# A change to a kernel

A Trainium2 kernel in raw Bass. Each change is traced through the code before it is run; then its result is given, and at the end why.

## The inputs

From the reference program:

~~~python
D_MODEL = 1024
BATCH = 1
SEQ = 256
DEPTH = 2
CHUNK = 64
Q_BLOCK = 128
HEAD_DIM = 64
ROPE_DIM = HEAD_DIM // 4
ROPE_THETA = 500000.0
RMS_EPS = 1e-6
A_HEADS = D_MODEL // (2 * HEAD_DIM)
A_WIDTH = A_HEADS * HEAD_DIM
B_HEADS = D_MODEL // (4 * HEAD_DIM)
B_QK_WIDTH = B_HEADS * 2 * HEAD_DIM
B_VDIM = 2 * HEAD_DIM
B_WIDTH = B_HEADS * B_VDIM
C_WIDTH = D_MODEL // 2
CONV_W = 3
D_HEADS = D_MODEL // (2 * HEAD_DIM)
D_WIDTH = D_HEADS * HEAD_DIM
D_LEFT_CHUNKS = 8
D_BAND = (D_LEFT_CHUNKS + 1) * CHUNK
REL_CLIP = 128
X_HEADS = 4
X_HEAD_DIM = D_MODEL // X_HEADS
N_MEM = 256
D_FF = 2816
N_EVEN = (DEPTH + 1) // 2
N_ODD = DEPTH // 2
EVEN_SIZES = (A_WIDTH, A_WIDTH, A_WIDTH, A_HEADS, B_QK_WIDTH, B_QK_WIDTH, B_WIDTH)
ODD_SIZES = (C_WIDTH, C_WIDTH, C_WIDTH, D_WIDTH, D_WIDTH, D_WIDTH)
EVEN_IN = 3 * A_WIDTH + A_HEADS + 2 * B_QK_WIDTH + B_WIDTH
ODD_IN = 3 * C_WIDTH + 3 * D_WIDTH
EVEN_MIX = A_WIDTH + B_WIDTH
ODD_MIX = C_WIDTH + D_WIDTH
RET_HEADS = 4
def setup_inputs(seed=0):
    out = dict(first_inputs(seed))
    for name, value in second_inputs(seed + 1).items():
        if name != "x":
            out[name + "_2"] = value
    return out
def setup_inputs(seed=0):
    import zlib
    import numpy as np
    out = dict(_drawn_inputs(seed))
    spreads = {}
    factors = {'odd_qk_gains': 8.0,
     'x_qk_gains': 4.244,
     'gla_b_a_2': 17.194,
     'ffn_post_norm_2': 2.785,
     'ffn_pre_norm_2': 3.062,
     'gla_w_a2_2': 2.703,
     'mix_norm_2': 2.764}
    for name, (base, spread) in spreads.items():
        noise = np.random.default_rng([zlib.crc32(name.encode()), seed]).standard_normal(out[name].shape)
        drawn = base * np.exp(spread * noise) if base else spread * noise
        out[name] = jnp.asarray(drawn.astype(out[name].dtype))
    for name, factor in factors.items():
        out[name] = (out[name] * factor).astype(out[name].dtype)
    return out
~~~

## The kernel

This version passes the check below. Parts that the changes do not touch are left out, as marked.

~~~python
from collections import namedtuple
from contextlib import ExitStack
import numpy as np
import concourse.bass as bass
from concourse import mybir
F32 = mybir.dt.float32
F32R = mybir.dt.float32r
I32 = mybir.dt.int32
ALU = mybir.AluOpType
ACT = mybir.ActivationFunctionType
AX = mybir.AxisListType
P = 128
T = 256
D = 1024
KB = D // P
FF = 2816
HB = FF // P
CW = 256
# ... lines 19 to 21 left out
GATE, UP, OTHER = range(3)
RING = 4
BANKS = 4
class Stages:
    pass
# ... lines 27 to 33 stand in the diff
        self.gen = 0
        self.fill = 0
        self.head = 0
        self.rot = 0
        self.att = 0
        self.pv = 0
        self.group = 0
        self.conv = 0
# ... lines 42 to 47 stand in the diff
    at, n = {}, 0
    for name, width in ([(f"ln{l}{j}", 8) for l in range(2) for j in range(5)]
                        + [("pre0", 8), ("pre1", 8), ("mix0", 8), ("mix1", 8), ("post0", 8), ("post1", 8), ("final", 8)]
                        + [("even", 4), ("odd", 2), ("subln", 1), ("x0", 4), ("x1", 4), ("conv", 12),
                           ("ba", 4), ("fb", 1)]):
        at[name] = n
        n += width
    return at, n
def plan_stream(io):
    loads, units, outs, lin = [], [], [], {}
    slot, holder = 0, [None] * RING
    def add(name, chunks, rows, mode, src, need, frees=lambda c: OTHER, width=CW, row0=0):
        nonlocal slot
        u0, o0, halves = len(units), len(outs), width // P
        for c, (w, col) in enumerate(chunks):
            if mode == "T" and slot % 2:
                slot = (slot + 1) % RING
            for k0 in range(row0, rows, 8):
                nk = min(8, rows - k0)
                loads.append((w[k0 * P:(k0 + nk) * P, col:col + width].rearrange("(k p) n -> p k n", p=P), nk, width))
                for half in range(halves):
                    out = o0 + halves * c + half
                    first, last = k0 == row0, k0 + nk == rows
                    if last:
                        outs.append((len(units), frees(c)))
                    i = len(units)
                    units.append(Unit(len(loads) - 1, half, k0, nk, first, last, out, mode, src,
                                      need if src != "hid" else HB * need + k0 + nk, slot, holder[slot],
                                      i + 2 if mode == "T" and half == 0 else i + 1))
                    holder[slot] = units[-1].held
                    slot = (slot + 1) % RING
        lin[name] = Linear(u0, len(units), o0, len(outs))
    def cols(w, c0, n):
        return [(w, c0 + c) for c in range(0, n, CW)]
    gen, fill = 0, 0
# ... lines 83 to 90 left out
    for n in range(2):
# ... lines 92 to 95 left out
        if n == 0:
            w, wo = io["even_w_in"][0], io["even_w_out"][0]
            project(w, ("aq", 0, 512), ("ak", 512, 512), ("av", 1024, 512))
            add("af", [(w, 1536)], KB, "F", "hn", gen, width=P)
            add("memk0", cols(kv, 0, D), KB, "F", "mn", fill)
            project(w, ("bq", 1544, 512), ("bk", 2056, 512), ("bv", 2568, 512))
        else:
            w, wo = io["odd_w_in"][0], io["odd_w_out"][0]
            project(w, ("dq", 1536, 512), ("dk", 2048, 512), ("dv", 2560, 512))
            add("memk1", cols(kv, 0, D), KB, "F", "mn", fill)
# ... lines 106 to 112 stand in the diff
        add(f"xo{n}a", cols(io["x_w_o"][n], 0, D), KB // 2, "F", "mn", fill)
        add(f"xo{n}b", cols(io["x_w_o"][n], 0, D), KB, "F", "mn", fill, row0=KB // 2)
        fill += 1
        ffn(2 * n + 1, fused(io["ffn2_w_in"][n]), io["ffn2_w_out"][n])
    for n in range(2):
# ... lines 118 to 120 left out
        if n == 0:
            w, wo = io["ab_w_in_2"][0], io["ab_w_out_2"][0]
            project(w, *((name, 512 * i, 512) for i, name in enumerate(("rq", "rk", "rv", "rg", "eq", "ek", "ev"))))
        else:
            w, wo = io["gla_w_in_2"][0], io["gla_w_out_2"][0]
# ... lines 126 to 132 stand in the diff
def build(nc, io, out):
    loads, units, outs, lin = plan_stream(io)
    GC, NG = gain_columns()
    freed, count = [], [0, 0, 0]
    for _, kind in outs:
        count[kind] += 1
# ... lines 139 to 145 left out
    with ExitStack() as ctx:
        def sb(name, shape, dt=F32):
            return ctx.enter_context(nc.sbuf_tensor(name, shape, dt))
        def sem(name):
            return ctx.enter_context(nc.semaphore(name))
# ... lines 151 to 160 left out
        t1 = sb("t1", [P, KB, T])
        t2 = sb("t2", [P, KB, T])
        keep = sb("keep", [P, 16, T])
        prob = sb("prob", [P, 3, 2, T])
# ... lines 165 to 176 left out
        work = sb("work", [P, 2 * HB, T])
        ident, ones, ones64, perm_rope, perm_ret = (mats[:, i, :] for i in range(5))
# ... lines 179 to 182 left out
        wide = ctx.enter_context(nc.psum_tensor("wide", [P, 4, 512], F32))
        raw_in = [sem(f"raw_in{i}") for i in range(RING)]
        w_hi_ready, w_lo_ready, unit_done = sem("w_hi_ready"), sem("w_lo_ready"), sem("unit_done")
        gate_evac, out_evac = sem("gate_evac"), sem("out_evac")
        hn_hi_ready, hn_lo_ready = sem("hn_hi_ready"), sem("hn_lo_ready")
        mn_hi_ready, mn_lo_ready = sem("mn_hi_ready"), sem("mn_lo_ready")
        silu_done, hid_mul, hid_hi_ready, hid_lo_ready = sem("silu_done"), sem("hid_mul"), sem("hid_hi_ready"), sem("hid_lo_ready")
        squares_added = sem("squares_added")
        squares, sums_done, std_done, normed = sem("squares"), sem("sums_done"), sem("std_done"), sem("normed")
        const_in, mats_in, mem_in, x_in = sem("const_in"), sem("mats_in"), sem("mem_in"), sem("x_in")
        dve_chain, act_chain, pool_chain = sem("dve_chain"), sem("act_chain"), sem("pool_chain")
        head_sq, head_sums, head_std, head_normed = sem("head_sq"), sem("head_sums"), sem("head_std"), sem("head_normed")
        rot_done, rot_added = sem("rot_done"), sem("rot_added")
        scores, biased, expd, probs, turned, turned_copied = (
            sem("scores"), sem("biased"), sem("expd"), sem("probs"), sem("turned"), sem("turned_copied"))
        attended, att_out = sem("attended"), sem("att_out")
        masks_in, pos_in, lam_in, wa_in, tables_in = (
            sem("masks_in"), sem("pos_in"), sem("lam_in"), sem("wa_in"), sem("tables_in"))
        gate_step = sem("gate_step")
        rope_step = sem("rope_step")
        lam_step = sem("lam_step")
        conv_done = sem("conv_done")
        ret_s, ret_p, ret_o, ret_copied = sem("ret_s"), sem("ret_p"), sem("ret_o"), sem("ret_copied")
# ... lines 206 to 211 stand in the diff
        band_in, band_turned, band_masked = sem("band_in"), sem("band_turned"), sem("band_masked")
        memk_out = work[:, 0:8, :]
        memv = work[:, 8:16, :].rearrange("p b t -> p (b t)").rearrange("p (i n) -> p i n", i=2)
        cat = keep[:, 0:8, :]
        def vals(a, nb):
            return work[:, a:a + nb, :].rearrange("p b t -> p (b t)").rearrange("p (i n) -> p i n", i=2)
# ... lines 218 to 223 left out
        causal, chunked = keep[:, 8:10, :], keep[:, 10:12, :]
        rope_c, rope_s = keep[:, 12:13, :], keep[:, 13:14, :]
        dil_bias = work[:, 4:6, :]
# ... lines 227 to 233 left out
        def half(a, h):
# ... lines 235 to 247 left out
        def order(s):
            c = Counts()
            def span(*names):
                return [i for name in names for i in range(lin[name].u0, lin[name].u1)]
            def project(*names):
                s.project(span(*names))
            def rms(gain=None):
                s.rms(c.norm, gain is not None and wants_column[c.gen - 1])
                c.norm += 1
            def residual(name, scale, gain):
                s.residual(c, name, scale, None if gain is None else GC[gain])
                c.gen += 1
# ... lines 260 to 266 stand in the diff
                c.pv += len(pvs)
                c.group += sum(1 for _, _, out in pvs if out)
            def mean(nb, per, gate, before=()):
                s.mean_norm(c, nb, per, gate, before)
                c.mean += 1
                c.meanb += nb
            def split_cat(a, b):
                s.cat_split(c, range(a, b))
            def rotate(src, perm, cs, sn, between=()):
                s.rotate(c, src, perm, cs, sn, between)
                c.rot += 4
# ... lines 278 to 280 left out
            for n in range(2):
# ... lines 282 to 284 left out
                c.fill += 1
                residual(f"down{2 * n}", 0.5, f"ln{n}1")
                rms("x")
                memk = span(f"memk{n}")
# ... lines 289 to 308 stand in the diff
                c.fill += 1
                residual(f"mixout{n}", 1.0, f"ln{n}2")
                s.cross_keys(c, n)
                rms("x")
                s.cross_attend(c, n, span(f"xq{n}"), span(f"xo{n}a"))
# ... lines 314 to 318 left out
            for n in range(2):
# ... lines 320 to 323 left out
                if n == 0:
                    project("rq", "rk")
                    rotate(work[:, 16:24, :], perm_ret, ret_c, ret_sn, span("rv"))
                    s.retention(span("rg"))
                    mean(4, 1, work[:, 24:28, :], span("eq"))
# ... lines 329 to 335 stand in the diff
                    s.gla_scores(span("gv"))
                    gr = span("gr")
                    s.gla_outputs(gr[0:4])
                    mean(8, 2, work[:, 24:32, :], gr[4:8])
                    split_cat(0, 8)
# ... lines 341 to 352 left out
        def wait_free(eng, o):
            if o >= BANKS:
                kind, n = freed[o - BANKS]
                eng.wait_ge((gate_evac, hid_mul, out_evac)[kind], n)
# ... lines 357 to 363 left out
        def next_of(weave, done, step, steps):
            n = len(weave) * (step + 1) // steps
            return n + 1 if n < len(weave) and units[weave[n]].mode == "T" and units[weave[n]].half else n
# ... lines 367 to 375 left out
        rsum = small[:, 22:28].rearrange("p (s q) -> p s q", s=3)
        rinv = small[:, 28:34].rearrange("p (s q) -> p s q", s=3)
        rinv_lam = small[:, 34:36]
        key_sq, key_sum, key_rstd = work[:, 24:32, :], work[:, 32:36, :], work[:, 36:40, :]
# ... lines 380 to 385 stand in the diff
        block = ctx.enter_context(nc.Block())
        @block.sync
        def _(sp):
            sp.dma_start(gains[:, :], io["gains"]).then_inc(const_in, 16)
            sp.dma_start(x[:, :, :], io["x"].rearrange("(k p) t -> p k t", p=P)).then_inc(x_in, 16)
            for r, (src, nk, width) in enumerate(loads):
                if r == 1:
                    sp.dma_start(mats[:, :, :], io["mats"]).then_inc(mats_in, 16)
                    sp.dma_start(colc[:, :], io["cols"]).then_inc(mats_in, 16)
                if r >= RING:
                    sp.wait_ge(w_lo_ready, last_of_load[r - RING] + 1)
                sp.dma_start(raw[:, r % RING, 0:nk, 0:width], src).then_inc(raw_in[r % RING], 16)
            for k in range(0, KB, 2):
                sp.wait_ge(normed, KB * MEM_NORMS + k + 2)
                sp.dma_start(out.rearrange("(k p) t -> p k t", p=P)[:, k:k + 2, :], t1[:, k:k + 2, :]).then_inc(final_out, 16)
            sp.wait_ge(final_out, 16 * KB // 2)
        @block.tensor
        def _(pe):
            s = Stages()
            state = Progress()
            def unit(i):
# ... lines 407 to 416 left out
                fresh = u.src != "hid" and (i == 0 or units[i - 1][8:10] + (units[i - 1].k0,) != u[8:10] + (u.k0,))
# ... lines 418 to 430 left out
                else:
# ... lines 432 to 434 left out
                    pair, t = u.slot - u.half, u.half
                    pe.wait_ge(w_hi_ready, i - u.half + 2)
                    pe.wait_ge(w_lo_ready, i - u.half + 2)
# ... lines 438 to 443 left out
                        mm = nc.tensor.matmul(bank, al, wh, start=False, stop=j == u.nk - 1)
                mm.then_inc(unit_done, 1)
                if state.sums is not None and u.src == "hn" and i >= BANKS - 1:
# ... lines 447 to 452 stand in the diff
            def sum_squares():
                i, column = state.sums
                state.sums = None
                pe.wait_ge(squares_added, 7 * (i + 1))
                mm = nc.tensor.matmul(wide[:, 0, 0:T], ones, t1[:, 0, :], start=True, stop=True)
# ... lines 458 to 470 left out
            def ffn_up(f, n, c, gain):
                l = lin[f"up{f}"]
                for j, i in enumerate(range(l.u0, l.u1)):
                    unit(i)
                    if n is not None and j == 11:
                        pe.wait_ge(squares_added, 7 * (c.norm + 1))
                        nc.tensor.matmul(wide[:, 1, 0:T], ones, t1[:, 0, :], start=True, stop=True).then_inc(sums_done, 1)
            def head_norm(c, src, nb, per, gain, before, after):
                take(before)
                pe.wait_ge(head_sq, c.head + 1)
# ... lines 481 to 486 left out
            def rotate(c, src, perm, cs, sn, between):
                if c.rot == 0:
                    pe.wait_ge(head_normed, c.head)
                else:
# ... lines 491 to 497 stand in the diff
                take(between)
            def attend(c, items, pvs, scale, between, final):
# ... lines 500 to 515 stand in the diff
                            o = wide[:, i % 2, T * t:T * t + T]
                            for e in range(len(q)):
                                mm = nc.tensor.matmul(o, q[e][:, P * t:P * t + P], k[e],
                                                      start=e == 0, stop=e == len(q) - 1 and gate is None)
                            if gate is not None:
# ... lines 521 to 524 left out
                    if i - 2 in pv_of:
                        n = pv_of[i - 2]
                        pe.wait_ge(probs, c.att + i - 1)
# ... lines 528 to 535 left out
                    if i - 3 in pv_of:
                        n = pv_of[i - 3]
                        pe.wait_ge(turned_copied, c.pv + n + 1)
                        if fresh and group:
                            pe.wait_ge(att_out, group)
                        for v, e, p0 in pvs[n][1]:
                            m = v.shape[2]
                            for kt in range(2):
                                mm = nc.tensor.matmul(wide[p0:p0 + m, 3, T * e:T * e + T], v[:, kt, :], probT[:, n % 2, kt, :],
                                                      start=kt == 0, stop=kt == 1)
# ... lines 546 to 554 stand in the diff
                    for b in range(2):
                        mm = nc.tensor.matmul(wide[:, 2 + b, :], ones, key_sum[:, 2 * b:2 * b + 2, :].rearrange("p b t -> p (b t)"),
                                              start=True, stop=True)
                    mm.then_inc(keys_sums, 1)
                def score(h):
# ... lines 560 to 562 left out
                    if h >= 2:
                        pe.wait_ge(biased, c.att + h - 1)
# ... lines 565 to 572 left out
                    if h >= 2:
                        pe.wait_ge(att_out, c.group + h - 1)
# ... lines 575 to 579 left out
                def turn(h):
                    pe.wait_ge(probs, c.att + h + 1)
# ... lines 582 to 588 left out
                def weigh(h):
                    pe.wait_ge(turned_copied, c.pv + h + 1)
                    pe.wait_ge(query_std, 4 * n + min(h + 2, 4))
                    if h:
                        pe.wait_ge(att_out, c.group + h)
# ... lines 594 to 621 left out
            def band_bias(c):
                pe.wait_ge(band_in, 16 * 9)
                pe.wait_ge(head_std, c.head)
                for h in range(8):
                    if h >= 4:
                        pe.wait_ge(band_masked, h - 3)
                    nc.tensor.matmul(wide[:, h % 4, :], reverse, band(h).rearrange("p q k -> p (q k)"), start=True, stop=True)\
# ... lines 629 to 639 stand in the diff
                            mm = nc.tensor.matmul(wide[:, h % 2, T * kt:T * kt + T], work[:, 20 + h, P * kt:P * kt + P],
                                                  work[:, 16 + h, :], start=True, stop=True)
                        mm.then_inc(ret_s, 1)
                    if h:
# ... lines 644 to 650 left out
                    upto = next_of(between, taken, h, 5)
                    take(between[taken:upto])
                    taken = upto
            def mean_norm(c, nb, per, gate, before):
                for step in range(2):
# ... lines 656 to 661 left out
                    src = cat if step == 0 else t1
# ... lines 663 to 726 left out
        def _(act):
            s = Stages()
            state = Progress()
            def link(ins):
                state.chain += 1
                ins.then_inc(act_chain, 1)
                act.wait_ge(act_chain, state.chain)
            def split_after(i):
                while state.split < len(units) and (units[state.split].free or 0) <= i + 1:
                    n, u = state.split, units[state.split]
                    act.wait_ge(raw_in[u.raw % RING], 16 * (u.raw // RING + 1))
                    if u.free is not None:
                        act.wait_ge(unit_done, u.free)
                    nc.scalar.activation(w_hi[:, u.slot, 0:u.nk, :], raw[:, u.raw % RING, 0:u.nk, P * u.half:P * u.half + P],
                                         ACT.Copy).then_inc(w_hi_ready, 1)
# ... lines 742 to 747 stand in the diff
            def logs():
                nc.scalar.preload_act_table_set("natural_log_exp_and_others")
            def rsqrt(out, mean_scale, sums, between):
                link(nc.scalar.activation(between, sums, ACT.Ln, scale=mean_scale, bias=eps_col))
                return nc.scalar.activation(out, between, ACT.Exp, scale=-0.5)
# ... lines 753 to 758 left out
            def square(k):
                nc.scalar.activation(t1[:, k, :], x[:, k, :], ACT.Square).then_inc(squares, 1)
            def first_fill(gain):
# ... lines 762 to 770 left out
                nc.scalar.activation(rope_s, hidf[:, 0:1, :], ACT.Sin).then_inc(rope_step, 1)
                nc.scalar.activation(hidf[:, 1:2, :], hidf[:, 0:1, :], ACT.Sin, scale=0.5).then_inc(rope_step, 1)
            def rms(i, column):
# ... lines 774 to 777 left out
                rsqrt(rstd[:, 0, :], 1.0 / D, wide[:, 0, 0:T], rstd[:, 1, :]).then_inc(std_done, 1)
# ... lines 779 to 793 left out
            def ffn_up(f, n, c, gain):
# ... lines 795 to 797 left out
                for ch in range(FF // CW):
# ... lines 799 to 807 left out
                    if n is not None and ch == 1:
                        act.wait_ge(mem_in, 16 * (n + 1))
                        for k in range(8):
                            nc.scalar.activation(t1[:, k, :], keep[:, k, :], ACT.Square).then_inc(squares, 1)
                    if n is not None and ch == 3:
                        act.wait_ge(sums_done, c.norm + 1)
                        rsqrt(t2[:, 0, :], 1.0 / D, wide[:, 1, 0:T], t2[:, 1, :]).then_inc(std_done, 1)
                        if c.fill:
                            act.wait_ge(unit_done, last_reader["mn", c.fill - 1] + 1)
                        for k in range(8):
                            act.wait_ge(normed, 8 * n + k + 1)
                            nc.scalar.activation(mn_hi[:, k, :], t1[:, k, :], ACT.Copy).then_inc(mn_hi_ready, 1)
            def cat_split(c, blocks):
                if c.group:
                    act.wait_ge(att_out, c.group)
                act.wait_ge(head_normed, c.head)
                if c.conv:
                    act.wait_ge(conv_done, 4 * c.conv)
                act.wait_ge(unit_done, last_reader["mn", c.fill - 1] + 1)
                for k in blocks:
                    if c.mean:
                        act.wait_ge(mean_normed, c.meanb - len(blocks) + k + 1)
                    cat_split_blocks([k])
            def cat_split_blocks(blocks):
                for k in blocks:
                    nc.scalar.activation(mn_hi[:, k, :], cat[:, k, :], ACT.Copy).then_inc(mn_hi_ready, 1)
            def head_norm(c, src, nb, per, gain, before, after):
                act.wait_ge(out_evac, state.evac)
                act.wait_ge(gate_step, 4)
                if c.group:
                    act.wait_ge(att_out, c.group)
                if c.head:
                    act.wait_ge(head_normed, c.head)
                nc.scalar.activation(t1[:, 0:nb, :], src, ACT.Square).then_inc(head_sq, 1)
                take(before)
                logs()
                act.wait_ge(head_sums, c.head + 1)
                o, i = t2[:, 0:nb, :].rearrange("p (b a) t -> p b (a t)", a=2), wide[:, 0:nb // 2, :]
# ... lines 846 to 855 stand in the diff
                        for qt in range(2):
                            p = prob[:, g % 3, qt, :]
                            e = nc.scalar.activation(p, p, ACT.Exp, bias=nmax[:, g % 3, qt:qt + 1],
                                                     accum_out=rsum[:, g % 3, qt:qt + 1])
                        e.then_inc(expd, 1)
                    if i - 2 in pv_of:
# ... lines 862 to 865 left out
                        nc.scalar.activation(probT[:, n % 2, :, :], wide[:, 2, :].rearrange("p (k q) -> p k q", k=2),
                                             ACT.Copy).then_inc(turned_copied, 1)
                    if final and i - 3 in pv_of and pvs[pv_of[i - 3]][2]:
# ... lines 869 to 877 stand in the diff
                def square_query(h):
                    act.wait_ge(out_evac, freed[units[xq[2 * h + 1]].out][1])
                    nc.scalar.activation(t1[:, 2 * h:2 * h + 2, :], work[:, 16 + 2 * h:18 + 2 * h, :], ACT.Square)\
# ... lines 881 to 889 left out
                def exponent(h):
# ... lines 891 to 896 left out
                    e.then_inc(expd, 1)
                def copy_turned(h):
# ... lines 899 to 901 left out
                    nc.scalar.activation(probT[:, h % 2, :, :], wide[:, 2, :].rearrange("p (k q) -> p k q", k=2),
                                         ACT.Copy).then_inc(turned_copied, 1)
                def high_out(h):
                    act.wait_ge(att_out, c.group + h + 1)
                    cat_split_blocks([2 * h, 2 * h + 1])
                act.wait_ge(unit_done, last_reader["mn", c.fill - 1] + 1)
# ... lines 908 to 960 left out
            def rotate(c, src, perm, cs, sn, between):
                take(between)
            def gla_gates(between):
# ... lines 964 to 976 left out
                nc.scalar.activation(work[:, 0:4, :], work[:, 0:4, :], ACT.Exp, scale=1.0 / 16.0).then_inc(gla_act, 1)
                last = b.rearrange("p h t -> p (h t)").rearrange("p (c j) -> p c j", j=64)[:, :, 63]
                nc.scalar.activation(g_decay, last, ACT.Exp, scale=1.0 / 16.0).then_inc(gla_act, 1)
# ... lines 980 to 994 left out
        def _(dve):
            s = Stages()
            state = Progress()
            def link(ins):
                state.chain += 1
                ins.then_inc(dve_chain, 1)
                dve.wait_ge(dve_chain, state.chain)
            def split_after(i):
                while state.split < len(units) and (units[state.split].free or 0) <= i + 1:
                    n, u = state.split, units[state.split]
                    dve.wait_ge(w_hi_ready, n + 1)
                    if u.free is not None:
                        dve.wait_ge(unit_done, u.free)
                    nc.vector.tensor_tensor(w_lo[:, u.slot, 0:u.nk, :], raw[:, u.raw % RING, 0:u.nk, P * u.half:P * u.half + P],
                                            w_hi[:, u.slot, 0:u.nk, :].bitcast(F32), ALU.subtract).then_inc(w_lo_ready, 1)
# ... lines 1010 to 1015 stand in the diff
                    if name == "af":
# ... lines 1017 to 1023 stand in the diff
                        ins = nc.vector.tensor_copy(dest_ap(i), ps)
                    elif u.mode == "F":
                        ins = nc.vector.tensor_tensor(dest_ap(i), ps, rstd[:, 0, :], ALU.mult)
                    else:
                        ins = nc.vector.tensor_scalar(dest_ap(i), ps, rcol[:, u.half:u.half + 1], None, ALU.mult)
                    ins.then_inc(out_evac, 1)
                    state.evac = freed[u.out][1]
                    split_after(i)
# ... lines 1032 to 1034 left out
                link(nc.vector.tensor_scalar(gain_col("subln"), gain_col("subln"), 1.0 - LAMBDA_INIT, None, ALU.mult))
# ... lines 1036 to 1043 left out
            def first_fill(gain):
# ... lines 1045 to 1052 left out
                nc.vector.tensor_reduce(lam_sum, pr, AX.X, ALU.add).then_inc(lam_step, 1)
# ... lines 1054 to 1079 left out
            def cat_split(c, blocks):
                for k in blocks:
                    dve.wait_ge(mn_hi_ready, 8 * c.fill + k + 1)
                    nc.vector.tensor_tensor(mn_lo[:, k, :], cat[:, k, :], mn_hi[:, k, :].bitcast(F32), ALU.subtract)\
# ... lines 1084 to 1090 stand in the diff
                    if u.last:
                        k = u.out - l.o0
                        dve.wait_ge(unit_done, n + 1)
                        if u.src == "hid":
                            link(nc.vector.scalar_tensor_tensor(hidf[:, k % 2, :], out_ap(u.out), scale, rstd[:, 0, :],
                                                                ALU.mult, ALU.mult))
                            nc.vector.tensor_tensor(x[:, k, :], x[:, k, :], hidf[:, k % 2, :], ALU.add).then_inc(out_evac, 1)
                        else:
                            nc.vector.tensor_tensor(x[:, k, :], x[:, k, :], out_ap(u.out), ALU.add).then_inc(out_evac, 1)
# ... lines 1100 to 1108 left out
            def ffn_up(f, n, c, gain):
                l = lin[f"up{f}"]
                def scaled(h):
# ... lines 1112 to 1127 left out
                for ch in range(FF // CW):
# ... lines 1129 to 1136 left out
                    if n is not None and ch == 3:
                        dve.wait_ge(std_done, c.norm + 1)
                        def mem_low(k):
                            dve.wait_ge(mn_hi_ready, 8 * c.fill + k + 1)
# ... lines 1141 to 1148 left out
            def head_norm(c, src, nb, per, gain, before, after):
                take(before)
                dve.wait_ge(head_std, c.head + 1)
                if not before:
                    dve.wait_ge(head_sq, c.head + 1)
                for b in range(nb):
                    ins = nc.vector.scalar_tensor_tensor(src[:, b, :], src[:, b, :], gain_col(gain[b]), t2[:, b, :],
                                                         ALU.mult, ALU.mult)
                ins.then_inc(head_normed, 1)
                take(after)
            def rotate(c, src, perm, cs, sn, between):
                if c.rot == 0:
                    dve.wait_ge(head_normed, c.head)
# ... lines 1162 to 1184 stand in the diff
                        dve.wait_ge(scores, g + 1)
                        if i - 3 in pv_of:
                            dve.wait_ge(turned, c.pv + pv_of[i - 3] + 1)
                        if i >= 2:
                            dve.wait_ge(probs, g - 1)
                        src = wide[:, i % 2, :].rearrange("p (q k) -> p q k", q=2)
# ... lines 1191 to 1197 stand in the diff
                        link(nc.vector.reciprocal(rinv[:, g % 3, :], rsum[:, g % 3, :]))
                        p = prob[:, g % 3, :, :]
                        if partner is None:
                            nc.vector.tensor_tensor(p, p, rinv[:, g % 3, :].unsqueeze(2).to_broadcast([P, 2, T]), ALU.mult)\
                                .then_inc(probs, 1)
                        else:
                            link(nc.vector.tensor_scalar(rinv_lam, rinv[:, g % 3, :], neg_lam, None, ALU.mult))
                            dve.wait_ge(probs, g)
                            for qt in range(2):
                                ins = nc.vector.scalar_tensor_tensor(p[:, qt, :], p[:, qt, :], rinv_lam[:, qt:qt + 1],
                                                                     prob[:, (g - 1) % 3, qt, :], ALU.mult, ALU.add)
                            ins.then_inc(probs, 1)
                    if i - 3 in pv_of and pvs[pv_of[i - 3]][2]:
                        n = pv_of[i - 3]
                        b = pvs[n][2]
                        dve.wait_ge(attended, c.pv + n + 1)
                        nc.vector.tensor_copy(cat[:, b[0]:b[-1] + 1, :],
# ... lines 1215 to 1223 stand in the diff
                nc.vector.tensor_tensor(key_sum, pairs[:, :, 0, :], pairs[:, :, 1, :], ALU.add).then_inc(keys_added, 1)
                k = memk_out.rearrange("p (h e) t -> p h e t", e=2)
                for e in range(2):
                    ins = nc.vector.tensor_scalar(k[:, :, e, :], k[:, :, e, :], x_gain[:, 2 * n + e:2 * n + e + 1], None, ALU.mult)
                ins.then_inc(keys_scaled, 1)
            def cross_attend(c, n, xq, xo):
                def bias(h):
# ... lines 1231 to 1237 left out
                    if h >= 2:
                        dve.wait_ge(probs, g - 1)
                    for qt in range(2):
                        ins = nc.vector.scalar_tensor_tensor(prob[:, g % 3, qt, :], wide[:, h % 2, T * qt:T * qt + T],
# ... lines 1242 to 1245 left out
                def normalise(h):
                    g = c.att + h
                    dve.wait_ge(expd, g + 1)
                    link(nc.vector.reciprocal(rinv[:, g % 3, :], rsum[:, g % 3, :]))
                    p = prob[:, g % 3, :, :]
                    nc.vector.tensor_tensor(p, p, rinv[:, g % 3, :].unsqueeze(2).to_broadcast([P, 2, T]), ALU.mult)\
                        .then_inc(probs, 1)
# ... lines 1253 to 1290 left out
            def band_bias(c):
                for h in range(8):
                    dve.wait_ge(band_turned, h + 1)
                    for qt in range(2):
                        ins = nc.vector.tensor_tensor(band(h)[:, qt, :], wide[:, h % 4, T * (1 - qt):T * (1 - qt) + T],
                                                      chunked_odd[:, qt, :], ALU.add)
                    ins.then_inc(band_masked, 1)
            def conv(ids):
                cb, cc, ch, y = work[:, 24:28, :], work[:, 28:32, :], work[:, 32:36, :], t1[:, 0:4, :]
# ... lines 1300 to 1310 left out
            def retention(between):
                taken = 0
                for h in range(5):
# ... lines 1314 to 1322 left out
                    upto = next_of(between, taken, h, 5)
                    take(between[taken:upto])
                    taken = upto
# ... lines 1326 to 1343 left out
            def gla_gates(between):
# ... lines 1345 to 1347 left out
                for h in range(4):
                    ins = nc.vector.tensor_scalar(z[:, h, :], wide[:, h, 0:T], gain_col(("ba", h)), None, ALU.add)
# ... lines 1350 to 1363 left out
            def gla_scores(between):
# ... lines 1365 to 1375 left out
                for r in range(2):
                    rows = slice(64 * r, 64 * r + 64)
                    ins = nc.vector.tensor_tensor(g_scores[rows, :, r::2, :].rearrange("p h c q -> p (h c) q"),
# ... lines 1379 to 1382 left out
            def gla_outputs(between):
                for n in range(3):
                    for h in range(4):
                        dve.wait_ge(gla_mm, 4 + 4 * n + h)
                        if n == 0:
                            ins = nc.vector.tensor_copy(g_state[:, 0, h, :], wide[:, h, 0:T])
                        else:
                            dve.wait_ge(gla_dve, 5 + 4 * (n - 1) + h + 1)
                            ins = nc.vector.scalar_tensor_tensor(g_state[:, n, h, :], g_state[:, n - 1, h, :],
# ... lines 1392 to 1408 left out
        def _(pool):
# ... lines 1410 to 1462 left out
def constants():
# ... lines 1464 to 1478 left out
    cols = np.zeros((P, 4), f32)
# ... lines 1480 to 1498 left out
    rot = np.stack([np.cos(ret), np.sin(ret), np.cos(dil), np.sin(dil)], axis=1).astype(f32)
# ... lines 1500 to 1532 left out
def kernel(**inputs):
# ... lines 1534 to 1539 left out
    io = {k[3:]: nc.dram_tensor(k, a.shape, mybir.dt.from_np(a.dtype), kind="ExternalInput").ap() for k, a in arrays.items()}
# ... lines 1541 to 1544 left out
~~~

## The check

Each version is built for the chip and then run in the instruction-level simulator with its race detector on. The run must end, and the outputs must be finite and agree with the reference within bounds. A version can fail by a data race, a semaphore race, a deadlock, NaN or inf, wrong values, a read of memory that it has not written, or a refusal by the build. The simulator fills memory that was never written with NaN and refuses most reads of bytes that still belong to an earlier tile. The race detector takes semaphore waits and drains, with what follows from them, as order. Queue order serves between TensorE's matmuls and transposes, except in the row-tile case below; on another engine it does not order a compute instruction's write after an earlier compute instruction's read, whatever the distance. It also counts as data races, when nothing orders them, two engines on one PSUM bank and 32-partition quadrant, reads included; two matmuls from different row tiles of one tiling mode into one bank and quadrant; and two Pool instructions in which different Q7 cores both read or both write the same 16 partitions, the cores being counted from each operand's start partition. A wait on an engine's compute instruction covers its earlier compute instructions. Most reads of SBUF or PSUM bytes last written under another tensor's name are refused, padding included.

## Change 1, to the kernel above

~~~diff
--- before.py
+++ after.py
@@ -27,7 +27,8 @@
 class Progress:
     def __init__(self):
         self.split = self.evac = self.chain = 0
-        self.sums = None
+        self.sums = self.at = None
+        self.scaled = 0
 class Counts:
     def __init__(self):
         self.norm = 0
@@ -42,6 +43,7 @@
         self.mean = 0
         self.meanb = 0
 Unit = namedtuple("Unit", "raw half k0 nk first last out mode src need slot free held")
+PARTIAL = ("xo0a", "xo1a", "mixout0a", "mixout2a")
 VALUES = ("av", "bv", "dv", "rv", "ev", "gv")
 Linear = namedtuple("Linear", "u0 u1 o0 o1")
 def gain_columns():
@@ -106,7 +108,9 @@
             project(w, ("cb", 0, 512), ("cc", 512, 512), ("ch", 1024, 512))
         add(f"memv{n}", cols(kv, D, D), KB, "T", "mn", fill)
         gen, fill = gen + 1, fill + 1
-        add(f"mixout{n}", cols(wo, 0, D), KB, "F", "mn", fill)
+        if n == 0:
+            add("mixout0a", cols(wo, 0, D), KB // 2, "F", "mn", fill)
+        add(f"mixout{n}", cols(wo, 0, D), KB, "F", "mn", fill, row0=0 if n else KB // 2)
         fill += 1
         project(io["x_w_q"][n], (f"xq{n}", 0, D))
         gen += 1
@@ -126,7 +130,9 @@
             add("ga", [(w, 2960)], KB, "F", "hn", gen, width=P)
             project(w, ("gq", 0, 512), ("gk", 512, 512), ("gv", 1024, 1024), ("gr", 2048, 1024))
         gen += 1
-        add(f"mixout{2 + n}", cols(wo, 0, D), KB, "F", "mn", fill)
+        if n == 0:
+            add("mixout2a", cols(wo, 0, D), KB // 2, "F", "mn", fill)
+        add(f"mixout{2 + n}", cols(wo, 0, D), KB, "F", "mn", fill, row0=0 if n else KB // 2)
         fill += 1
         ffn(5 + 2 * n, paired(io["ffn_post_w_gate_2"][n], io["ffn_post_w_up_2"][n]), io["ffn_post_w_down_2"][n])
     return loads, units, outs, lin
@@ -206,6 +212,7 @@
         gla_mm, gla_dve, gla_act = sem("gla_mm"), sem("gla_dve"), sem("gla_act")
         mean_off, mean_sums, mean_act, mean_normed = sem("mean_off"), sem("mean_sums"), sem("mean_act"), sem("mean_normed")
         final_out = sem("final_out")
+        inverted = sem("inverted")
         keys_sq, keys_added, keys_scaled, keys_sums, keys_std = (
             sem("keys_sq"), sem("keys_added"), sem("keys_scaled"), sem("keys_sums"), sem("keys_std"))
         query_sq, query_sums, query_std = sem("query_sq"), sem("query_sums"), sem("query_std")
@@ -260,7 +267,14 @@
             def head(src, nb, per, gain, before=(), after=()):
                 s.head_norm(c, src, nb, per, gain, before, after)
                 c.head += 1
-            def att(kind, between=(), final=False):
+            def spread(ids, steps=11):
+                lists, taken = [], 0
+                for i in range(steps):
+                    upto = next_of(ids, taken, i, steps)
+                    lists.append(ids[taken:upto])
+                    taken = upto
+                return lists
+            def att(kind, between, final=False):
                 items, pvs, scale = attention(kind)
                 s.attend(c, items, pvs, scale, between, final)
                 c.att += len(items)
@@ -289,20 +303,19 @@
                 if n == 0:
                     project("aq", "ak", "av", "af")
                     s.forget_gates(c)
-                    head(work[:, 16:24, :], 8, 64, ["even"] * 4 + [("even", 1)] * 4, memk[0:4], memk[4:8])
-                    att("A", span("bq", "bk"))
-                    memv = span("memv0")
-                    head(work[:, 24:32, :], 8, 64, [("even", 2)] * 4 + [("even", 3)] * 4, span("bv"), memv[0:4])
-                    rotate(work[:, 24:32, :], perm_rope, rope_c, rope_s, memv[4:8])
-                    split_cat(0, 4)
-                    att("B")
-                    head(cat[:, 4:8, :], 4, 128, ["subln"] * 4)
+                    head(work[:, 16:24, :], 8, 64, ["even"] * 4 + [("even", 1)] * 4, memk[0:2], memk[2:5])
+                    att("A", spread(memk[5:8] + span("bq", "bk")))
+                    bv, memv, half = span("bv"), span("memv0"), span("mixout0a")
+                    head(work[:, 24:32, :], 8, 64, [("even", 2)] * 4 + [("even", 3)] * 4, bv[0:2], bv[2:4] + memv[0:2])
+                    rotate(work[:, 24:32, :], perm_rope, rope_c, rope_s, memv[2:4])
+                    att("B", [memv[4:6], memv[6:8], [(0, 4)], half[0:1], half[1:2], half[2:3], half[3:4], [], [], [], []])
+                    head(cat[:, 4:8, :], 4, 128, ["subln"] * 4, half[4:6], half[6:8])
                     split_cat(4, 8)
                 else:
                     project("dq", "dk", "dv")
                     head(work[:, 16:24, :], 8, 64, ["odd"] * 4 + [("odd", 1)] * 4, memk[0:4], memk[4:8])
                     s.band_bias(c)
-                    att("D", span("cb", "cc", "ch"))
+                    att("D", spread(span("cb", "cc", "ch")))
                     s.conv(span("memv1"))
                     c.conv += 1
                     split_cat(0, 8)
@@ -329,7 +342,7 @@
                     split_cat(0, 4)
                     project("ek")
                     rotate(work[:, 28:36, :], perm_rope, dil_c, dil_sn, span("ev"))
-                    att("E", final=True)
+                    att("E", spread(span("mixout2a")), final=True)
                 else:
                     project("ga", "gq")
                     s.gla_gates(span("gk"))
@@ -380,6 +393,8 @@
         query_rstd = small[:, 50:58].rearrange("p (h q) -> p h q", h=4)
         x_gain = small[:, 58:62]
         lam_sum, lam_exp, neg_lam = small[:, 40:42], small[:, 42:44], small[:, 44:45]
+        def scale_by_act(items):
+            return items[0][2] is chunked or items[0][2] is dil_bias
         fills = {"hn": (hn_hi, hn_lo, hn_hi_ready, hn_lo_ready), "mn": (mn_hi, mn_lo, mn_hi_ready, mn_lo_ready)}
         def forget_z(i):
             return t2[0:8, 2 + i, :]
@@ -447,6 +462,8 @@
                     sum_squares()
             def take(ids):
                 for i in ids:
+                    if isinstance(i, tuple):
+                        continue
                     unit(i)
                     if units[i].last:
                         state.evac = freed[units[i].out][1]
@@ -491,7 +508,7 @@
                     pe.wait_ge(out_evac, state.evac)
                 if c.mean:
                     pe.wait_ge(mean_act, 6 * c.mean)
-                for b in range(4):
+                for b in (0, 2, 1, 3):
                     pe_rot = nc.tensor.matmul(wide[:, b, :], perm, src[:, 2 * b:2 * b + 2, :].rearrange("p b t -> p (b t)"),
                                               start=True, stop=True)
                     pe_rot.then_inc(rot_done, 1)
@@ -500,16 +517,17 @@
                 pv_of = {it: n for n, (it, _, _) in enumerate(pvs)}
                 pe.wait_ge(head_std, c.head)
                 pe.wait_ge(head_normed, c.head)
-                if c.rot:
-                    pe.wait_ge(rot_added, c.rot)
+                rotated = scale_by_act(items)
                 if c.mean:
                     pe.wait_ge(mean_act, 6 * c.mean)
                 if items[0][3] is not None:
                     pe.wait_ge(gate_step, 4)
-                group, fresh, taken = c.group, True, 0
+                group, fresh = c.group, True
                 for i in range(len(items) + 3):
                     if i < len(items):
                         q, k, bias, gate, _ = items[i]
+                        if rotated and i % 4 == 0:
+                            pe.wait_ge(rot_added, c.rot - 2 + i // 2)
                         if i >= 2:
                             pe.wait_ge(biased, c.att + i - 1)
                         for t in range(2):
@@ -546,9 +564,7 @@
                         mm.then_inc(attended, 1)
                         fresh = bool(pvs[n][2])
                         group += fresh
-                    upto = next_of(between, taken, i, len(items) + 3)
-                    take(between[taken:upto])
-                    taken = upto
+                    take(between[i])
             def cross_attend(c, n, xq, xo):
                 def key_sums():
                     pe.wait_ge(keys_added, n + 1)
@@ -629,11 +645,12 @@
                         .then_inc(band_turned, 1)
                 pe.wait_ge(band_masked, 8)
             def retention(between):
-                pe.wait_ge(rot_added, 8)
                 pe.wait_ge(out_evac, state.evac)
                 v, taken = vals(36, 4), 0
                 for h in range(5):
                     if h < 4:
+                        if h % 2 == 0:
+                            pe.wait_ge(rot_added, 6 + h)
                         if h >= 2:
                             pe.wait_ge(ret_p, h - 1)
                         for kt in range(2):
@@ -742,6 +759,9 @@
                     state.split = n + 1
             def take(ids):
                 for i in ids:
+                    if isinstance(i, tuple):
+                        cat_split(state.at, range(*i))
+                        continue
                     if units[i].last:
                         state.evac = freed[units[i].out][1]
                     split_after(i)
@@ -846,10 +866,20 @@
                 rsqrt(o, 1.0 / per, i, o).then_inc(head_std, 1)
                 take(after)
             def attend(c, items, pvs, scale, between, final):
-                pv_of, taken, group = {it: n for n, (it, _, _) in enumerate(pvs)}, 0, c.group
+                pv_of, group = {it: n for n, (it, _, _) in enumerate(pvs)}, c.group
+                by_act = scale_by_act(items)
+                state.at = c
                 if final:
                     act.wait_ge(unit_done, last_reader["mn", c.fill - 1] + 1)
                 for i in range(len(items) + 3):
+                    if by_act and 1 <= i <= len(items) and items[i - 1][4] is None:
+                        g = c.att + i - 1
+                        state.scaled += 1
+                        act.wait_ge(inverted, state.scaled)
+                        for qt in range(2):
+                            p = prob[:, g % 3, qt, :]
+                            e = nc.scalar.activation(p, p, ACT.Copy, scale=rinv[:, g % 3, qt:qt + 1])
+                        e.then_inc(probs, 1)
                     if i < len(items):
                         g = c.att + i
                         act.wait_ge(biased, g + 1)
@@ -869,9 +899,7 @@
                         group += 1
                         act.wait_ge(att_out, group)
                         cat_split_blocks(pvs[pv_of[i - 3]][2])
-                    upto = next_of(between, taken, i, len(items) + 3)
-                    take(between[taken:upto])
-                    taken = upto
+                    take(between[i])
             def cross_keys(c, n):
                 nc.scalar.activation(key_sq, memk_out, ACT.Square).then_inc(keys_sq, 1)
             def cross_attend(c, n, xq, xo):
@@ -1010,6 +1038,9 @@
                     state.split = n + 1
             def take(ids):
                 for i in ids:
+                    if isinstance(i, tuple):
+                        cat_split(state.at, range(*i))
+                        continue
                     u, name = units[i], name_of[i]
                     dve.wait_ge(unit_done, i + 1)
                     ps = out_ap(u.out)
@@ -1017,7 +1048,7 @@
                         ins = nc.vector.tensor_tensor(forget_z(0), ps[0:8], rstd[0:8, 0, :], ALU.mult)
                     elif name == "ga":
                         ins = nc.vector.tensor_tensor(t2[96:128, 6, :], ps[96:128], rstd[96:128, 0, :], ALU.mult)
-                    elif name in ("xo0a", "xo1a"):
+                    elif name in PARTIAL:
                         k = u.out - lin[name].o0
                         ins = nc.vector.tensor_tensor(x[:, k, :], x[:, k, :], ps, ALU.add)
                     elif u.src == "mn":
@@ -1084,7 +1115,7 @@
                         .then_inc(mn_lo_ready, 1)
             def residual(c, name, scale, gain):
                 l, later = lin[name], []
-                if name in ("xo0b", "xo1b"):
+                if name in ("xo0b", "xo1b", "mixout0", "mixout2"):
                     dve.wait_ge(out_evac, freed[l.o0 - 1][1])
                 for n in range(l.u0, l.u1):
                     u = units[n]
@@ -1162,23 +1193,26 @@
                 else:
                     dve.wait_ge(tables_in, 16 * 3)
                     dve.wait_ge(out_evac, state.evac)
-                for b in range(4):
-                    pair = src[:, 2 * b:2 * b + 2, :]
-                    dve.wait_ge(rot_done, c.rot + b + 1)
-                    nc.vector.tensor_tensor(t1[:, 2 * b:2 * b + 2, :], wide[:, b, :].rearrange("p (a t) -> p a t", a=2),
+                for n, b in enumerate((0, 2, 1, 3)):
+                    pair, turned_pair = src[:, 2 * b:2 * b + 2, :], t1[:, 2 * b:2 * b + 2, :]
+                    dve.wait_ge(rot_done, c.rot + n + 1)
+                    nc.vector.tensor_tensor(turned_pair, wide[:, b, :].rearrange("p (a t) -> p a t", a=2),
                                             sn.to_broadcast([P, 2, T]), ALU.mult)
-                    ins = nc.vector.tensor_tensor(pair, pair, cs.to_broadcast([P, 2, T]), ALU.mult)
-                link(ins)
-                for b in range(4):
-                    pair = src[:, 2 * b:2 * b + 2, :]
-                    nc.vector.tensor_tensor(pair, pair, t1[:, 2 * b:2 * b + 2, :], ALU.add).then_inc(rot_added, 1)
+                    link(nc.vector.tensor_tensor(pair, pair, cs.to_broadcast([P, 2, T]), ALU.mult))
+                    nc.vector.tensor_tensor(pair, pair, turned_pair, ALU.add).then_inc(rot_added, 1)
                 take(between)
             def attend(c, items, pvs, scale, between, final):
-                pv_of, taken = {it: n for n, (it, _, _) in enumerate(pvs)}, 0
+                pv_of = {it: n for n, (it, _, _) in enumerate(pvs)}
+                by_act = scale_by_act(items)
+                state.at = c
                 dve.wait_ge(masks_in, 32)
                 if c.head == 4:
                     dve.wait_ge(band_masked, 8)
                 for i in range(len(items) + 3):
+                    if by_act and 1 <= i <= len(items) and items[i - 1][4] is None:
+                        g = c.att + i - 1
+                        dve.wait_ge(expd, g + 1)
+                        nc.vector.reciprocal(rinv[:, g % 3, :], rsum[:, g % 3, :]).then_inc(inverted, 1)
                     if i < len(items):
                         g = c.att + i
                         bias = items[i][2]
@@ -1191,7 +1225,7 @@
                         link(nc.vector.scalar_tensor_tensor(prob[:, g % 3, :, :], src, scale, bias, ALU.mult, ALU.add))
                         nc.vector.tensor_reduce(nmax[:, g % 3, :], prob[:, g % 3, :, :], AX.X, ALU.max, negate=True)\
                             .then_inc(biased, 1)
-                    if 1 <= i <= len(items):
+                    if 1 <= i <= len(items) and not (by_act and items[i - 1][4] is None):
                         g = c.att + i - 1
                         partner = items[i - 1][4]
                         dve.wait_ge(expd, g + 1)
@@ -1215,9 +1249,7 @@
                                               wide[:, 3, 0:T * len(b)].rearrange("p (b t) -> p b t", t=T)).then_inc(att_out, 1)
                         if final:
                             cat_split(c, b)
-                    upto = next_of(between, taken, i, len(items) + 3)
-                    take(between[taken:upto])
-                    taken = upto
+                    take(between[i])
             def cross_keys(c, n):
                 dve.wait_ge(keys_sq, n + 1)
                 pairs = key_sq.rearrange("p (h e) t -> p h e t", e=2)
~~~

### Trace

1. Hunks in order.
- `Progress` gains `at`, `scaled`. `PARTIAL` names four half projections.
- `plan_stream` splits `mixout0` and `mixout2` into rows 0-3 (`mixout0a`, `mixout2a`) and rows 4-7.
- New semaphore `inverted`. `spread` makes eleven lists; `att` takes `between` as lists.
- The n = 0 order changes: `memk`, `bv`, `memv`, half of `mixout0` and a tuple `(0, 4)` move into `head`, `rotate`, `att`. E receives `mixout2a`.
- `scale_by_act` marks kinds with bias `chunked` or `dil_bias`.
- PE: `take` skips tuples; `rotate` goes in bank order 0, 2, 1, 3; `attend` waits on `rot_added` in two steps; `retention` likewise.
- ACT: tuples call `cat_split`; `attend` scales `prob` by `rinv`.
- DVE: tuples, `PARTIAL`, `residual` waits, `rotate` reordered, reciprocal increments `inverted`.

2. The stream. `mixout0a` has 4 chunks of 2 halves, 8 units with `nk` 4; `mixout0` starts at `row0` 4. Issue order is `memk[0:2]`, `[2:5]`, `[5:8]`, `bq`, `bk`, `bv`, `memv`, `mixout0a`, the stream order. T pairs stay together: `bv[0:2]`, `bv[2:4]`, `memv` in twos. The list for B has eleven entries; with 4 heads of two 64-wide parts it has 8 items and 11 trips, so `between[10]` exists. The name `half` becomes local in `order`; no printed line of `order` calls the function `half`. The unprinted lines of `order` cannot be checked.

3. Do `probs` increments from two engines make a semaphore race? In B, item 0 is scaled by ACT after `act.wait_ge(inverted, 1)`. Item 1 is combined by DVE after `dve.wait_ge(probs, g)`, which needs item 0. Item 2's reciprocal follows item 1's combine on DVE, and ACT waits for `inverted` 2, which covers DVE's earlier increment. The increments are therefore in a chain, and the wait on `inverted` closes this.

4. Is `rinv` safe for ACT? ACT reads slot g%3 after `inverted`. The next write of that slot is three items on, after DVE has waited `expd` for item g+2; that ACT `Exp` is issued after the scaling, and the wait covers ACT's earlier instructions. The reciprocal reads `rsum` after `expd`. The ACT write of `prob` follows its own earlier `Exp` of the same slot through `inverted`, which itself follows `expd`. Closed. ACT's `scale=rinv[...]` is a [P, 1] pointer operand, which an ACTIVATE takes.

5. Does the tuple `(0, 4)` stall? At trip 2 of B, ACT waits `att_out` for A's groups, `head_normed`, and the last reader of the previous "mn" fill. `memv[6:8]`, the last readers, are issued by PE at trip 1. DVE then waits `mn_hi_ready`. PE needs the split only for `half[0:1]` at trip 3. No cycle appears in the printed lines.

6. Rotation data. `for n, b in enumerate((0, 2, 1, 3))`: pair 0 is blocks 0-1, pair 2 blocks 4-5, pair 1 blocks 2-3, pair 3 blocks 6-7. For B `c.rot` is 4 in `attend`, so trip 0 waits for `rot_added` 2 and trip 4 for 4. Items 0-3 read blocks 0-1 of q and of k, with two heads to a block; those are pairs 0 and 2. The SBUF operands are covered.

7. Does the old wait also protect PSUM? The removed `pe.wait_ge(rot_added, c.rot)` came after every DVE read of `wide[:, b, :]`, banks 0 to 3. Now `rot_added` 2 means that DVE has read banks 0 and 2 only. Bank 1 is read at n = 2 by `nc.vector.tensor_tensor(turned_pair, wide[:, b, :]...)`, bank 3 at n = 3. Scores go to `o = wide[:, i % 2, T * t:T * t + T]`. Item 0 writes bank 0, already read. Item 1 writes bank 1.

8. What holds item 1 back? At i = 1, `i % 4 == 0` is false and `if i >= 2: pe.wait_ge(biased, ...)` is false. The printed head of `attend` has `head_std`, `head_normed`, `mean_act`, `gate_step`; none is raised after DVE's n = 2 read. Only units taken between trips could order it.

9. Units in B. PE takes `memv[2:4]` in `rotate` and `memv[4:6]` after trip 0. `memv[4:6]` need the banks of `memv[0:2]`, evacuated by DVE in `head`'s `after`, before `rotate`. Their slots are freed by `memv[0]` and `memv[1]` (`held` is the index of `memv[0]` plus 2 for both), so DVE splits them in `take` of `memv[1]`, again before `rotate`. `memv[2:4]` are earlier still. Their waits on `w_lo_ready` and `out_evac` thus do not cover the n = 2 read.

10. E, the same test. `c.rot` is 12, trip 0 waits for 10. `ev` sits in the PE's `rotate`; its banks and slots come from `ek`, done before the rotation. `spread` of 8 units gives 8*1//11 = 0 units at trip 0, so item 1 follows item 0 with no wait between. Bank 1 is open here as well.

11. Retention: h = 0 waits for 6 and h = 1 writes bank 1 too. Here `pe.wait_ge(out_evac, state.evac)` covers `rv`, which DVE evacuates after the whole rotation; that orders it. `attend` has no such line.

12. Banks 2 and 3 in `attend`: later writes come at i >= 2, after `biased` of item 0, which DVE raises after `rotate`. Those close. Only item 1 on bank 1 is bare.

13. Weighing. In B a TensorE write of `wide` bank 1 and a VectorE read of the same bank, over all quadrants, have no semaphore path between them. The Trainium skill's PSUM page states that two engines on one bank and quadrant at once raise a collision, and that guarding must go by bank. The values might also be overwritten before DVE reads them, but the unordered pair is there on every schedule, so it ranks first. The forecast is a data race, met first in attention B after the rotation.

Verdict before the run: it fails with a data race (chance of passing: 6 in 100).

### Result

The version failed with a data race.

~~~text
PsumBankConflict: PSUM bank conflict (core 0): PE WRITE(wide) and the earlier DVE READ(wide) both use PSUM bank 5, partitions 0-31, and nothing orders them: the earlier instruction is DVE instruction #345 and engine PE is only synchronized with DVE instructions through #344.
Prior Instruction I-27058 : DVE TensorTensor wait:S[rot_done]>=3 out=[dt.float32@t1_set+512:[[2048, 128], [1, 512]]] in=[dt.float32@wide_set+512:[[2048, 128], [1, 512]], dt.float32@keep_set+3328:[[4096, 128], [0, 2], [1, 256]]] op=AluOpType.mult 
Current Instruction I-3948 :  PE Matmult out=[dt.float32@wide_set+512:[[2048, 128], [1, 256]]] in=[dt.float32@work_set+728064:[[11264, 64], [1, 256]], dt.float32@work_set+727040:[[11264, 64], [1, 128]]] start_tensor_calc=True stop_tensor_calc=True tile_size=(64, 128) tile_position=(64, 0) 
~~~

## Trying a fix

Steps 7 to 10 found it: I-3948 is item 1's score matmul into `wide` bank 1, PSUM bank 5, unordered with DVE #345, I-27058, waiting `rot_done` 3. A repair needs `rot_added` at `c.rot - 1` before item 1; this same line also serves attention E.

~~~diff
--- before.py
+++ after.py
@@ -529,4 +529,6 @@
                         if rotated and i % 4 == 0:
                             pe.wait_ge(rot_added, c.rot - 2 + i // 2)
+                        if rotated and i == 1:
+                            pe.wait_ge(rot_added, c.rot - 1)
                         if i >= 2:
                             pe.wait_ge(biased, c.att + i - 1)
~~~

The third `rot_added` of a rotation follows DVE's read of bank 1, so item 1 can no longer meet it, in B or in E. DVE reaches that increment from the four rotation matmuls alone, already issued by PE, so no cycle arises. Item 0 still starts after two pairs, and banks 2 and 3 stay behind `biased`. The remaining risk is a second fault in the moved units or the scaling by ACT, partly in left-out lines; none appears in printed ones. Chance of passing: 84 in 100.

The patched version passed the check.

The run confirms that no race is left in B or E on the simulated schedule; the wait was not tested for E alone, and the patched version was not run on a chip. The patch cures the fault and gives up the overlap of item 1 with the third pair. "from the four rotation matmuls alone" is false: that increment needs three of them, and DVE's `rotate` also waits `head_normed`, or `tables_in` and `out_evac`.

## Why change 1 failed

The rule is that accesses of two engines to one PSUM bank and 32-partition quadrant must be ordered, reads included, whatever SBUF data is ready; both accesses here cover all four quadrants. It comes from the check and from the Trainium skill's PSUM page. The earlier passing kernel was protected by `pe.wait_ge(rot_added, c.rot)`, after all four reads.

A run on hardware can go wrong too: the PSUM page says the hardware does not arbitrate and that collisions raise an error and give wrong data. An early score would also overwrite the rotated values.

The trace in hindsight. The forecast was right, by the true cause: steps 7 and 8 decided it, and step 9 ruled out ordering by `memv`; the message confirms the pair.

One false step. Step 6: "with two heads to a block" for B. `B_QK_WIDTH` is 4 * 2 * 64 = 512, four blocks for four heads, so one head to a block, as two 64-wide parts. Its conclusion about pairs 0 and 2 stands.

Steps 2, 6 and 10 lean on the left-out `attention(kind)` for items. The second fault of step 10, item 1 of E on bank 1, was not shown by a run of its own, since the message names the place in B. In the patched version the same line makes item 1 of E wait for `rot_added` 11, after the read of bank 1.

To carry over. When a wait for all of a producer's steps is split into earlier partial waits, check which PSUM banks those steps have finished reading as well as which SBUF data is ready, for each item issued before the next wait.
